# A change to a kernel

A Trainium2 kernel in Tile. Each change is traced through the code before it is run; then its result is given, and at the end why.

## The inputs

From the reference program:

~~~python
D_MODEL = 1024
BATCH = 1
SEQ = 2048
DEPTH = 1
DEC_BATCH = 8
DEC_SEQ = 4
PAST_LEN = 16384
PAGE_SIZE = 128
D_MIX = D_MODEL
GLA_HEADS = 4
GLA_DV = (D_MIX // 2) // GLA_HEADS
GLA_DK = GLA_DV // 2
GLA_KW = GLA_HEADS * GLA_DK
GLA_VW = GLA_HEADS * GLA_DV
GLA_GATE_RANK = 16
GLA_GATE_TAU = 16.0
SSD_INNER = D_MIX - GLA_VW
SSD_HEAD_DIM = 64
SSD_HEADS = SSD_INNER // SSD_HEAD_DIM
SSD_GROUPS = 2
SSD_STATE = 128
SSD_CONV = 4
SSD_CONV_CH = SSD_INNER + 2 * SSD_GROUPS * SSD_STATE
CHUNK = 64
MEM_LEN = 256
XA_HEADS = 4
XA_HEAD_DIM = D_MODEL // XA_HEADS
D_FF = -(-8 * D_MODEL // (3 * 256)) * 256
IN_SIZES = (GLA_KW, GLA_KW, GLA_VW, GLA_VW, GLA_GATE_RANK, SSD_INNER, SSD_CONV_CH, SSD_HEADS)
IN_COLS = sum(IN_SIZES)
EPS = 1e-6
kernel_name = 'hymba_gla_ssd_xmem_step'
~~~

The reference program's inputs, by name, type and shape:

~~~text
x_prompt: float32 [1, 2048, 1024]
x_sample: float32 [8, 4, 1024]
mem_prompt: float32 [1, 256, 1024]
state_gla: float32 [1, 8, 4, 64, 128]
state_ssm: float32 [1, 8, 8, 64, 128]
state_conv: float32 [1, 8, 3, 1024]
cache_mem_k: float32 [1, 8, 256, 4, 256]
cache_mem_v: float32 [1, 8, 256, 4, 256]
ln_mix_pre: float32 [1, 1024]
ln_mix_post: float32 [1, 1024]
w_in: float32 [1, 1024, 3096]
gla_gate_w2: float32 [1, 16, 256]
gla_gate_b: float32 [1, 256]
gla_norm_w: float32 [1, 128]
ssd_conv_w: float32 [1, 4, 1024]
ssd_conv_b: float32 [1, 1024]
ssd_dt_bias: float32 [1, 8]
ssd_A_log: float32 [1, 8]
ssd_D: float32 [1, 8]
ssd_norm_w: float32 [1, 512]
w_out: float32 [1, 1024, 1024]
ln_xa_pre: float32 [1, 1024]
ln_xa_post: float32 [1, 1024]
mem_norm_w: float32 [1, 1024]
w_xq: float32 [1, 1024, 1024]
w_xk: float32 [1, 1024, 1024]
w_xv: float32 [1, 1024, 1024]
w_xo: float32 [1, 1024, 1024]
ln_ffn_pre: float32 [1, 1024]
ln_ffn_post: float32 [1, 1024]
w_gate: float32 [1, 1024, 2816]
w_up: float32 [1, 1024, 2816]
w_down: float32 [1, 2816, 1024]
~~~

## The kernel

This version passes the check below. Parts that the changes do not touch are left out, as marked.

~~~python
from collections import deque
from contextlib import ExitStack
import numpy as np
import concourse.bass as bass
import concourse.tile as tile
from concourse import mybir
from concourse._compat import with_exitstack
from concourse.masks import make_identity
F32 = mybir.dt.float32
F32R = mybir.dt.float32r
I32 = mybir.dt.int32
AF = mybir.ActivationFunctionType
ALU = mybir.AluOpType
PSUM = bass.MemoryType.PSUM
P = 128
D = 1024
KT = D // P
BT = 512
CH = 128
NS = 32
NR = 8
FF = 2816
FT = FF // P
EPS = 1e-6
MEM = 256
AHEAD = 50
COLS = dict(gmix=KT, gxa=KT, gff=KT, gmem=KT, gate_b=2, glaw=1, convw=32, convb=8, dtb=8, alog=8, D=4, ssd_w=4)
def f(ap):
    return ap.bitcast(F32)
@with_exitstack
def hymba_kernel(ctx: ExitStack, tc: tile.TileContext, a: dict, o: dict, dbg: dict | None = None):
# ... lines 32 to 34 left out
    NB = seq // BT
    NCH = BT // CH
    const = ctx.enter_context(tc.tile_pool(name="const", bufs=1))
    sctx = ctx.enter_context(ExitStack())
    samp = sctx.enter_context(tc.tile_pool(name="samp", bufs=1, side="right"))
    wp = ctx.enter_context(tc.tile_pool(name="wp", bufs=2))
    small = ctx.enter_context(tc.tile_pool(name="small", bufs=4))
    acc = ctx.enter_context(tc.tile_pool(name="acc", bufs=4, space=PSUM))
    mx = ctx.enter_context(tc.tile_pool(name="mx", bufs=4, space=PSUM))
    def mxt():
        return mx.tile([P, 512], F32, name="mx")
    def acct():
        return acc.tile([P, 512], F32, name="acc")
    side, back = deque(), deque()
    def step(q):
        while q:
            try:
                next(q[0])
                return
            except StopIteration:
                q.popleft()
    def drain(q):
        while q:
            step(q)
    mixT = tc.dram_tile([P, 8, seq], F32, name="mixT")
    def cload(name, shape, src, eng=None):
        t = const.tile(shape, F32, name=name)
        (eng or nc.scalar).dma_start(out=t, in_=src)
        return t
    ident = const.tile([P, P], F32, name="ident")
    make_identity(nc, ident)
    ones = const.tile([P, P], F32, name="ones")
    nc.vector.memset(ones, 1.0)
    onesr = const.tile([P, P], F32R, name="onesr")
    nc.vector.memset(f(onesr), 1.0)
    epst = const.tile([P, 1], F32, name="epst")
    nc.vector.memset(epst, EPS)
    nhalf = const.tile([P, 8], F32, name="nhalf")
# ... lines 73 to 78 left out
    gmix, gxa, gff, gmem, gate_b, glaw, convb, dtb, alog, Dw, ssdw = (
        cv[n] for n in ("gmix", "gxa", "gff", "gmem", "gate_b", "glaw", "convb", "dtb", "alog", "D", "ssd_w"))
    convw = cv["convw"].rearrange("p (i j) -> p i j", j=4)
    last = [None]
    def wload(src, pieces=1, pool=None):
        raw = wp.tile([P, 1024], F32, name="wraw", bufs=3)
        nc.sync.dma_start(out=raw, in_=src)
        hi = (pool or wp).tile([P, 1024], F32R, name="whi")
        lo = (pool or wp).tile([P, 1024], F32R, name="wlo")
        w = 1024 // pieces
        with tc.high_priority(offset=AHEAD):
            for c in range(pieces):
                cs = slice(c * w, (c + 1) * w)
                last[0] = nc.scalar.activation(hi[:, cs], raw[:, cs], AF.Copy)
                nc.vector.tensor_tensor(lo[:, cs], raw[:, cs], f(hi)[:, cs], op=ALU.subtract)
        return raw, hi, lo
    def three(ps, wh, wl, ah, al, start, stop):
        nc.tensor.matmul(ps, lhsT=wh, rhs=ah, start=start, stop=False)
        nc.tensor.matmul(ps, lhsT=wh, rhs=al, start=False, stop=False)
        nc.tensor.matmul(ps, lhsT=wl, rhs=ah, start=False, stop=stop)
    def rstd_of(ss, n, width, rows=P, cols=1):
        ms = small.tile([P, 8], F32, name="ms")
        nc.vector.tensor_scalar(ms[:rows, :cols], ss, 1.0 / width, EPS, op0=ALU.mult, op1=ALU.add)
        rs = small.tile([P, 8], F32, name=n)
        nc.gpsimd.tensor_tensor(out=rs[:rows, :cols], in0=ms[:rows, :cols], in1=nhalf[:rows, :cols], op=ALU.pow)
        return rs
    def fold(dst, ps):
        nc.vector.tensor_copy(dst, ps[0:32])
        for g in range(1, 4):
            nc.vector.tensor_tensor(dst, ps[32 * g:32 * g + 32], dst, op=ALU.add)
    def softplus(out, ps, pl, rows, n):
        w = 8 * n
        x = pl.tile([P, 32], F32, name="spx")[:rows, :w]
        nc.vector.tensor_tensor(x.rearrange("p (c h) -> p c h", h=8), ps.rearrange("p (c h) -> p c h", h=8),
                                dtb[:rows].unsqueeze(1).broadcast_to([rows, n, 8]), op=ALU.add)
        e = pl.tile([P, 32], F32, name="spe")[:rows, :w]
        nc.scalar.activation(e, x, AF.Abs)
        nc.scalar.activation(e, e, AF.Exp, scale=-1.0)
        s = pl.tile([P, 32], F32, name="sps")[:rows, :w]
# ... lines 118 to 121 left out
        p = pl.tile([P, 32], F32, name="spp")[:rows, :w]
# ... lines 123 to 128 left out
    def logsig(out, pss, pl, w):
        t = pl.tile([P, 2, w], F32, name="lsg", bufs=1)
        for j, ps in enumerate(pss):
            nc.scalar.activation(t[:, j], ps[:, 0:w], AF.Abs, bias=gate_b[:, j:j + 1])
            nc.vector.tensor_scalar(out[:, j], ps[:, 0:w], gate_b[:, j:j + 1], 0.0, op0=ALU.add, op1=ALU.min)
        nc.scalar.activation(t, t, AF.Exp, scale=-1.0)
        nc.scalar.activation(t, t, AF.Ln, bias=1.0)
        nc.vector.tensor_tensor(out, out, t, op=ALU.subtract)
    s_xbc = samp.tile([P, 8, NR, 7], F32, name="s_xbc")
    s_z = samp.tile([P, 4, NS], F32, name="s_z")
    s_g = samp.tile([P, 4, NS], F32, name="s_g")
    s_q = samp.tile([P, 2, NS], F32, name="s_q")
    s_k = samp.tile([P, 2, NS], F32, name="s_k")
    s_sp = samp.tile([40, NS], F32, name="s_sp")
    s_v = samp.tile([NS, 512], F32, name="s_v")
    lctx = ExitStack()
    pa1 = lctx.enter_context(tc.tile_pool(name="pa1", bufs=1, reuse_waits="tile"))
    lpool = {}
    def left_pool(name):
        lpool[name] = lctx.enter_context(tc.tile_pool(name=name, bufs=1, reuse_waits="tile"))
    actx = ExitStack()
    def right_pool(name):
        return actx.enter_context(tc.tile_pool(name=name, bufs=1, side="right", reuse_waits="tile"))
# ... lines 152 to 154 left out
    def tables(name):
        tc.keep_in_program_order(nc.scalar.preload_act_table_set(name))
    xst, rbs = {}, {}
    def tokens(b):
        has_s = b == 0
        T = BT + (NS if has_s else 0)
        rb = pa1.tile([P, T], F32, name="rb")
        rcol = None
        if has_s:
            xt = pa1.tile([P, D], F32, name="xt")
            nc.scalar.dma_start(out=xt[:NS], in_=a["xs"])
            sss = small.tile([P, 8], F32, name="ss")
            nc.scalar.activation(xt[:NS], xt[:NS], AF.Square, accum_out=sss[:NS, 0:1])
            rss = rstd_of(sss[:NS, 0:1], "rs", D, rows=NS)
            dg = pa1.tile([P, P], F32, name="dg", bufs=2)
# ... lines 170 to 173 left out
            rcol = pa1.tile([P, 8], F32, name="rcol")
            nc.vector.tensor_copy(rcol[:NS, 4:5], rss[:NS, 0:1])
        ss = small.tile([P, 8], F32, name="ss")
        for i in range(4):
            if has_s:
                xt = pa.tile([P, D], F32, name=("E", "M", "lsg", "R")[i])
            else:
                xt = pa1.tile([P, D], F32, name="xt")
# ... lines 182 to 187 left out
        for i in range(4):
            dg = pa1.tile([P, P], F32, name="dg", bufs=2)
# ... lines 190 to 193 left out
    def activations(b):
        has_s = b == 0
        T = BT + (NS if has_s else 0)
        xh, xl = [], []
        sx = None
        if has_s:
            sx = pa1.tile([P, 8, NS], F32, name="sx")
# ... lines 201 to 203 left out
        if has_s:
            for c in range(4):
                t = pa.tile([P, 4, BT], F32, name=("z", "bd")[c // 2]) if c % 2 == 0 else t
# ... lines 207 to 209 left out
        for kt in range(KT):
            h = pa1.tile([P, T], F32R, name=f"xh{kt}")
            l = pa1.tile([P, T], F32R, name=f"xl{kt}")
# ... lines 213 to 218 left out
            else:
                xr = pa1.tile([P, T], F32, name="xr", bufs=2)
# ... lines 221 to 233 left out
    ahead = const.tile([P, 8], F32, name="ahead")
    nc.scalar.activation(ahead, alog, AF.Exp)
    nc.vector.tensor_scalar(ahead, ahead, -1.0, None, op0=ALU.mult)
    triu = const.tile([P, P], F32, name="triu")
    nc.gpsimd.affine_select(out=triu, in_=ones, pattern=[[1, P]], compare_op=ALU.is_ge, fill=0.0, base=0, channel_multiplier=-1)
    maski = const.tile([P, P], I32, name="maski")
    nc.vector.tensor_copy(maski, triu)
    carry = pstate.tile([P, 8, 3], F32, name="carry")
    nc.vector.memset(carry, 0.0)
    Sg = pstate.tile([P, 2, P], F32, name="Sg")
    nc.vector.memset(Sg, 0.0)
    Ss = pstate.tile([P, 512], F32, name="Ss")
    nc.vector.memset(Ss, 0.0)
    sel = pstate.tile([P, 4, 32], F32R, name="sel")
    nc.vector.memset(f(sel), 0.0)
    bsel = pstate.tile([64, 4, P], F32R, name="bsel")
# ... lines 250 to 253 left out
    bmask = pstate.tile([16, 8], F32, name="bmask")
    nc.vector.tensor_tensor(bmask, ident[:16, 0:8], ident[:16, 8:16], op=ALU.add)
    rmask = pstate.tile([P, BT], F32, name="rmask")
# ... lines 257 to 259 left out
    wqk = tc.dram_tile([2, 4, P, 2, 512], F32, name="wqk")
    wvo = tc.dram_tile([2, 4, P, 2, 512], F32, name="wvo")
    def memory():
      with ExitStack() as mctx:
        pm = mctx.enter_context(tc.tile_pool(name="pm", bufs=1, side="right"))
        def mt_(shape, name, dt=F32, bufs=1):
            return pm.tile(shape, dt, name=name, bufs=bufs)
# ... lines 267 to 269 left out
        def load(q):
            r = mt_([P, 2, MEM], "memr", bufs=2)
            nc.scalar.dma_start(out=r, in_=a["memT"][q * 2 * P:(q + 1) * 2 * P].rearrange("(k p) m -> p k m", p=P))
            raws.append(r)
        def parts(q):
            r = raws[q]
            for k in range(2):
                kt = 2 * q + k
                nc.scalar.activation(mh[:, kt], r[:, k], AF.Copy, scale=gmem[:, kt:kt + 1])
                nc.vector.scalar_tensor_tensor(ml[:, kt], r[:, k], gmem[:, kt:kt + 1], f(mh)[:, kt], op0=ALU.mult, op1=ALU.subtract)
# ... lines 280 to 305 left out
        def mload(src):
            count[0] += 1
            return wload(src, 2, None if count[0] % 2 else pm)
        def features(unit, out, u, hi, lo):
            _, wh, wl = mload(unit)
            ps = acct()
            for kt in range(KT):
                k0 = kt * P
                three(ps[:, 0:MEM], wh[:, k0:k0 + P], wl[:, k0:k0 + P], mh[:, kt], ml[:, kt], kt == 0, kt == KT - 1)
            raw = mt_([P, MEM], "kraw", bufs=2)
            nc.vector.tensor_tensor(raw, ps[:, 0:MEM], rbm, op=ALU.mult)
            nc.scalar.activation(hi[:, u % 2], raw, AF.Copy)
            nc.vector.tensor_tensor(lo[:, u % 2], raw, f(hi)[:, u % 2], op=ALU.subtract)
            nc.gpsimd.dma_start(out=out[u * P:(u + 1) * P], in_=raw)
# ... lines 320 to 332 left out
        def fold_vo(n, h, Vh, Vl):
            pss = [acct() for _ in range(2)]
            _, wh, wl = mload(a["w_xo"][n, h])
            for mt in range(2):
                for d in range(2):
                    ms = slice(mt * P, (mt + 1) * P)
                    three(pss[mt], Vh[:, d, ms], Vl[:, d, ms], wh[:, d * 512:(d + 1) * 512], wl[:, d * 512:(d + 1) * 512], d == 0, d == 1)
            for mt in range(2):
                t = mt_([P, 512], "fold", bufs=2)
                nc.scalar.copy(t, pss[mt])
                nc.gpsimd.dma_start(out=wvo[n, h][:, mt], in_=t)
# ... lines 344 to 358 left out
    def block(b):
        has_s = b == 0
        T = BT + (NS if has_s else 0)
        segs = [(0, 272), (272, 544)] if has_s else [(0, 512)]
        xh, xl, sx = xst.pop(b)
        rb, rcol = rbs.pop(b)
        def beside():
            step(side)
            for _ in range(3):
                step(back)
        def pieces(pss):
            if has_s:
                return [(pss[0][:, 0:272], 0, 272, False), (pss[1][:, 0:240], 272, 512, False), (pss[1][:, 240:272], 0, 32, True)]
            return [(pss[0], 0, 512, False)]
        def fm(u):
            _, wh, wl = w_first.pop() if w_first else wload(a["w_in_fm"][u])
            pss = [mxt() if has_s and u == 2 else acct() for _ in segs]
            for kt in range(KT):
                k0 = kt * P
                for si, (n0, n1) in enumerate(segs):
                    three(pss[si][:, :n1 - n0], wh[:, k0:k0 + P], wl[:, k0:k0 + P], xh[kt][:, n0:n1], xl[kt][:, n0:n1],
                          kt == 0, kt == KT - 1)
                if kt == 3 and u > 2:
                    step(back)
            return pieces(pss)
        def fm_narrow(u):
            raw = wp.tile([P, 1024], F32, name="wraw", bufs=3)
            nc.sync.dma_start(out=raw, in_=a["w_in_fm"][u])
            both = wp.tile([P, 1024], F32R, name="whi")
# ... lines 388 to 397 left out
        def keep(dst, pp, lo, hi, of_s):
            if has_s:
                r = rb[:, BT:T] if of_s else rb[:, lo:hi]
                if len(dst.shape) == 3:
                    pp, r = (t.rearrange("p (r t) -> p r t", t=4) for t in (pp, r))
                nc.vector.tensor_tensor(dst, pp, r, op=ALU.mult)
            else:
                nc.scalar.copy(dst, pp)
        xc_ = pa.tile([P, 8, BT], F32, name="xc")
        xc = [xc_[:, i] for i in range(8)]
        for i in range(8):
            pre = pa.tile([P, 3 + BT], F32, name="pre", bufs=2)
# ... lines 410 to 419 left out
        sp = pa.tile([40, BT], F32, name="sp")
# ... lines 421 to 431 left out
        dt = pa.tile([P, 32], F32, name="dt")
        lcl = pa.tile([P, 64], F32, name="lcl")
        lc, ll = lcl[:, 0:32], lcl[:, 32:64]
        wl_ = pa.tile([P, 64], F32, name="wl_")
        wdec, ell = wl_[:, 0:32], wl_[:, 32:64]
        lcT = pa.tile([16, BT], F32, name="lcT")
        def decays():
# ... lines 439 to 442 left out
            dA = pa.tile([P, 32], F32, name="dA")
# ... lines 444 to 453 left out
            hl = pa.tile([P, NCH, 16], F32R, name="hl")
# ... lines 455 to 463 left out
        em = pa.tile([P, 2, NCH], F32, name="em")
        el = pa.tile([P, 2, NCH], F32, name="el")
        ebl = pa.tile([P, 2, NCH], F32, name="ebl")
        bb = pa.tile([P, 4, BT], F32, name="bd")
# ... lines 468 to 490 left out
        z_ = pa.tile([P, 4, BT], F32, name="z")
# ... lines 492 to 497 left out
        if has_s:
            drain(back)
            late["pa2"] = right_pool("pa2")
            for i in range(2):
                am = late["pa2"].tile([P, 4, P], F32, name=f"attm{i}")
# ... lines 503 to 505 left out
        gt = pa2.tile([P, 4, BT], F32, name="gt")
# ... lines 507 to 514 left out
        def ssd_first(c):
            cs = slice(c * CH, (c + 1) * CH)
            R = pa.tile([16, 8, CH], F32R, name="R")
            nc.gpsimd.tensor_tensor(out=R, in0=lcT[:, cs].unsqueeze(1).broadcast_to([16, 8, CH]),
                                    in1=bmask.unsqueeze(2).broadcast_to([16, 8, CH]), op=ALU.mult)
            E = pa.tile([P, 8, CH], F32, name="E")
            M = pa.tile([P, 8, CH], F32, name="M")
# ... lines 522 to 524 left out
            xdt = pa.tile([P, 512], F32, name="xdt")
            nc.vector.tensor_tensor(v3(xdt), v3(px), dt[:, c * 8:(c + 1) * 8].unsqueeze(2).broadcast_to([P, 8, 64]), op=ALU.mult)
            xw = pa.tile([P, 512], F32, name="xw")
# ... lines 528 to 531 left out
            Bt = pa.tile([P, 256], F32, name="Bt")
# ... lines 533 to 536 left out
            cbm = pa.tile([P, 2, CH], F32, name="cbm")
# ... lines 538 to 553 left out
        def ssd_second(c, E, M, xdt, xw, Bt):
# ... lines 555 to 561 left out
            for j in range(4):
                yt = pa.tile([P, CH], F32, name="yt", bufs=2)
# ... lines 564 to 570 left out
        def chunks(first, second):
            t = first(0)
            yield
            for c in range(NCH):
                second(c, *t)
                if c + 1 < NCH:
                    t = first(c + 1)
                yield
# ... lines 579 to 581 left out
        q = pa2.tile([P, 2, BT], F32, name="q")
        k = pa2.tile([P, 2, BT], F32, name="k")
# ... lines 584 to 603 left out
        v = [pa2.tile([P, 512], F32, name=f"v{i}") for i in range(4)]
# ... lines 605 to 632 left out
        osq_ = pa.tile([P, 4, BT], F32, name="bd")
        osq = [osq_[:, i] for i in range(4)]
        def gla_first(c):
# ... lines 636 to 648 left out
            kt_ = pa2.tile([P, 256], F32, name="kt_")
            nc.scalar.copy(kt_, pk[:, 0:256])
            return am, kt_
        def gla_second(c, am, kt_):
            cs = slice(c * CH, (c + 1) * CH)
            Sp = pa2.tile([P, 2, P], F32, name="Sp")
# ... lines 655 to 681 left out
    def normed(tiles, sqs, groups, first, width, gains, b):
        pa2 = late["pa2"]
        def squares(i):
            if sqs is None:
                sq = pa2.tile([P, BT], F32, name="ysq", bufs=2)
                nc.gpsimd.tensor_tensor(out=sq, in0=tiles[i], in1=tiles[i], op=ALU.mult)
            else:
                sq = sqs[i]
            hi = pa2.tile([P, BT], F32R, name="sqh", bufs=2)
            nc.scalar.activation(hi, sq, AF.Copy)
            lo = pa2.tile([P, BT], F32R, name="sql", bufs=2)
            nc.gpsimd.tensor_tensor(out=lo, in0=sq, in1=f(hi), op=ALU.subtract)
            return hi, lo
# ... lines 695 to 705 left out
        r = pa2.tile([32, BT], F32, name="nr")
        nc.scalar.activation(r, ps[0:32], AF.Ln, scale=1.0 / width, bias=epst[0:32])
        nc.scalar.activation(r, r, AF.Exp, scale=-0.5)
        hl = pa2.tile([64, BT], F32R, name="nrhl")
# ... lines 710 to 713 left out
        for i in range(4):
# ... lines 715 to 718 left out
            mt = pa2.tile([P, BT], F32, name="mt", bufs=2)
# ... lines 720 to 728 left out
    def finish_a():
        drain(side)
        nc.scalar.dma_start(out=o["conv_p"], in_=carry)
        nc.scalar.dma_start(out=o["gla_p"], in_=Sg)
        nc.scalar.dma_start(out=o["ssm_p"], in_=Ss)
        actx.close()
# ... lines 735 to 737 left out
    def sample_mixer():
      samp2, mixS, rsel, rmk = (sm2[n] for n in ("pool", "mixS", "rsel", "rmk"))
      with ExitStack() as mctx:
        pm = mctx.enter_context(tc.tile_pool(name="sm", bufs=1, side="right", reuse_waits="tile"))
        def mt_(shape, name, dt=F32, bufs=1):
            return pm.tile(shape, dt, name=name, bufs=bufs)
# ... lines 744 to 762 left out
        def gla_state(r):
            t = mt_([P, 2, P], "Gs", bufs=2)
            nc.sync.dma_start(out=t, in_=a["state_gla"][r])
            return t
        def ssm_state(r):
            t = mt_([P, 512], "Ms", bufs=2)
            nc.sync.dma_start(out=t, in_=a["state_ssm"][r])
            return t
# ... lines 771 to 786 left out
        def sample_ssd():
# ... lines 788 to 820 left out
            R = mt_([8, 8, NS], "sR")
# ... lines 822 to 825 left out
            M = mt_([NS, 8, NS], "sM")
# ... lines 827 to 902 left out
        def sample_gla():
# ... lines 904 to 938 left out
            for h in range(4):
                nc.tensor.matmul(po[32 * h:32 * h + 32, 0:P], lhsT=am[:, h], rhs=s_v[:, h * P:(h + 1) * P], start=True, stop=False, tile_position=(0, 32 * h))
            for r in range(NR):
                qm = mt_([P, 4, NS], "gqm", bufs=2)
                nc.vector.tensor_tensor(qm, qz.rearrange("p j q t -> p (j q) t"), rmkt[:, r:r + 1].broadcast_to([P, 4, NS]), op=ALU.mult)
                Gr = gla_state(r)
                for h in range(4):
                    nc.tensor.matmul(po[32 * h:32 * h + 32, 0:P], lhsT=qm[:, h], rhs=Gr[:, h // 2], start=False, stop=r == NR - 1, tile_position=(0, 32 * h))
                yield
            ot = mt_([P, P], "got")
            ss = small.tile([P, 8], F32, name="ss")
# ... lines 950 to 974 left out
        yield
        yield from sample_ssd()
        yield from sample_gla()
    def both():
        step(side)
        step(back)
    def proj_tm(units, ah, al, s_act, done, s_done, beside=both, mid=None, last=False):
        nu = units.shape[1]
        for n in range(2):
            pss = [acct() for _ in range(4)]
            psv = mxt() if s_act else None
            def part(i, u, wh, wl):
                for kk in range(2):
                    kt = 2 * u + kk
                    three(pss[i], ah(kt, i), al(kt, i), wh[:, kk * 512:(kk + 1) * 512], wl[:, kk * 512:(kk + 1) * 512],
                          kt == 0, kt == 2 * nu - 1)
            tail = 2 if last and n == 1 else 0
            for u in range(nu - tail):
                wr, wh, wl = wload(units[n, u])
                for i in range(4):
                    part(i, u, wh, wl)
                    if i % 2 == 1:
                        beside()
                if s_act:
                    for kk in range(2):
                        kt = 2 * u + kk
                        g0 = (kt % 4) * 32
                        nc.tensor.matmul(psv[g0:g0 + 32], lhsT=s_act(kt), rhs=wr[:, kk * 512:(kk + 1) * 512], start=kt < 4,
                                         stop=kt >= 2 * nu - 4, tile_position=(0, g0))
            ends = [(u, *wload(units[n, u])[1:]) for u in range(nu - tail, nu)]
            for i in range(4):
                for u, wh, wl in ends:
                    part(i, u, wh, wl)
                done(n, i, pss[i])
            if s_act:
                s_done(n, psv)
            if n == 0 and mid:
                mid()
    def proj_fm(unit, ah, al, has_s):
        _, wh, wl = wload(unit)
        segs = [(0, 272), (272, 544)] if has_s else [(0, 512)]
        pss = [acct() for _ in segs]
        for kt in range(KT):
            k0 = kt * P
            for ps, (n0, n1) in zip(pss, segs):
                three(ps[:, :n1 - n0], wh[:, k0:k0 + P], wl[:, k0:k0 + P], ah[kt // 4][:, kt % 4, n0:n1], al[kt // 4][:, kt % 4, n0:n1],
                      kt == 0, kt == KT - 1)
        return [(ps[:, :n1 - n0], n0, n1) for ps, (n0, n1) in zip(pss, segs)]
    def norm_split(pool, parts, rows, gain, hi, lo, c0):
        hn = pool.tile([P, D], F32, name="hn")
        ss = small.tile([P, 8], F32, name="ss")
        w = D // len(parts)
        for n, p in enumerate(parts):
            nc.scalar.activation(hn[:rows, n * w:(n + 1) * w], p[:rows], AF.Square, accum_out=ss[:rows, n:n + 1])
        if len(parts) == 2:
            nc.vector.tensor_tensor(ss[:rows, 2:3], ss[:rows, 0:1], ss[:rows, 1:2], op=ALU.add)
        rs = rstd_of(ss[:rows, 2:3] if len(parts) == 2 else ss[:rows, 0:1], "rs", D, rows=rows)
        for n, p in enumerate(parts):
            nc.vector.tensor_scalar(hn[:rows, n * w:(n + 1) * w], p[:rows], rs[:rows, 0:1], None, op0=ALU.mult)
        yield
        for n in range(2):
            ps = mxt()
            for kk in range(4):
                kt = 4 * n + kk
                nc.tensor.transpose(ps[:, kk * rows:(kk + 1) * rows], hn[:rows, kt * P:(kt + 1) * P], ident[:rows, :rows])
            t = pool.tile([P, 512], F32, name="t512", bufs=2)
            tv = t[:, 0:4 * rows].rearrange("p (k t) -> p k t", t=rows)
            nc.vector.tensor_tensor(tv, ps[:, 0:4 * rows].rearrange("p (k t) -> p k t", t=rows),
                                    gain[:, 4 * n:4 * n + 4].unsqueeze(2).broadcast_to([P, 4, rows]), op=ALU.mult)
            nc.scalar.activation(hi[n][:, :, c0:c0 + rows], tv, AF.Copy)
            nc.gpsimd.tensor_tensor(out=lo[n][:, :, c0:c0 + rows], in0=tv, in1=f(hi[n])[:, :, c0:c0 + rows], op=ALU.subtract)
    def keep_half(t, ps, gain, ss):
        nc.vector.tensor_tensor(t, ps, gain, op=ALU.mult)
        nc.scalar.activation(ps, ps, AF.Square, accum_out=ss)
    def residual(parts, ss, rows, xs):
        st = small.tile([P, 8], F32, name="st", bufs=2)
        nc.vector.tensor_tensor(st[:rows, 0:1], ss[:rows, 0:1], ss[:rows, 1:2], op=ALU.add)
        rs = rstd_of(st[:rows, 0:1], "rs", D, rows=rows)
        for m, x in zip(parts, xs):
            nc.vector.scalar_tensor_tensor(m[:rows], m[:rows], rs[:rows, 0:1], x[:rows], op0=ALU.mult, op1=ALU.add)
    xctx = ExitStack()
    px = None
    def post_gain(pool, name, src, n, **kw):
        t = pool.tile([P, 512], F32, name=name, **kw)
        nc.scalar.dma_start(out=t, in_=a[src][:, n * 512:(n + 1) * 512].broadcast_to([P, 512]))
        return t
    def halves(pool):
        return [pool.tile([P, 4, BT], F32R, name="a", bufs=4) for _ in range(2)]
    def split(hi, lo, raw):
        nc.scalar.activation(hi, raw, AF.Copy)
        nc.vector.tensor_tensor(lo, raw, f(hi), op=ALU.subtract)
    tok = lambda t: (lambda kt, i: t[kt // 4][:, kt % 4, i * P:(i + 1) * P])
    half = lambda t: [t[:, 0:512], t[:, 512:1024]]
    hdst = lambda b, i, n: hX[b * BT + i * P:b * BT + (i + 1) * P, n * 512:(n + 1) * 512]
    hh, pp = {}, {}
    def end_x():
        while side:
            both()
    def x_mix(b, mid=None):
        xm = lpool["xm"]
        ah, al = halves(xm), halves(xm)
        for kt in range(KT):
            raw = xm.tile([P, BT], F32, name="raw", bufs=2)
            nc.scalar.dma_start(out=raw, in_=mixT[:, kt, b * BT:(b + 1) * BT])
            split(ah[kt // 4][:, kt % 4], al[kt // 4][:, kt % 4], raw)
        sss = [small.tile([P, 8], F32, name="sq2", bufs=8) for _ in range(4)]
        ht = [[None, None] for _ in range(4)]
        ga = {}
        ga[0] = post_gain(xm, "ga0", "ln_mix_post", 0)
        def done(n, i, ps):
            if n not in ga:
                ga[n] = post_gain(px, "ga", "ln_mix_post", n, bufs=2)
            ht[i][n] = xm.tile([P, 512], F32, name="h0", bufs=4) if n == 0 else px.tile([P, 512], F32, name="h1", bufs=4)
            keep_half(ht[i][n], ps, ga[n], sss[i][:, n:n + 1])
        proj_tm(a["w_out"], tok(ah), tok(al), None, done, None, mid=mid)
        end_x()
        if "xh" not in lpool:
            left_pool("xh")
        hh[b] = halves(lpool["xh"]), halves(lpool["xh"])
        def post():
            for i in range(4):
                x = px.tile([P, D], F32, name="x")
                nc.scalar.dma_start(out=x, in_=a["x"][b * BT + i * P:b * BT + (i + 1) * P])
                residual(ht[i], sss[i], P, half(x))
                for n in range(2):
                    nc.scalar.dma_start(out=hdst(b, i, n), in_=ht[i][n])
                yield from norm_split(px, ht[i], P, gxa, *hh[b], i * P)
                yield
        side.append(post())
    def x_scores(b):
        ph, pl = pp[b] = halves(px), halves(px)
        ah, al = hh.pop(b)
        def softmax(n, i, ps):
            sm = small.tile([P, 8], F32, name="sm")
            nm = small.tile([P, 8], F32, name="nm")
            p = px.tile([P, 2, MEM], F32, name="p", bufs=4)
            pv = ps.rearrange("p (h m) -> p h m", m=MEM)
            nc.vector.tensor_reduce(nm[:, 0:2], pv, axis=mybir.AxisListType.X, op=ALU.max, negate=True)
            for hd in range(2):
                nc.scalar.activation(p[:, hd], pv[:, hd], AF.Exp, bias=nm[:, hd:hd + 1], accum_out=sm[:, hd:hd + 1])
            nc.vector.reciprocal(sm[:, 0:2], sm[:, 0:2])
            for hd in range(2):
                nc.vector.tensor_scalar(p[:, hd], p[:, hd], sm[:, hd:hd + 1], None, op0=ALU.mult)
            def turn():
                pt = mxt()
                for j in range(4):
                    nc.tensor.transpose(pt[:, j * P:(j + 1) * P], p[:, j // 2, (j % 2) * P:(j % 2 + 1) * P], ident)
                pv = pt.rearrange("p (k t) -> p k t", t=P)
                cs = slice(i * P, (i + 1) * P)
                nc.scalar.activation(ph[n][:, :, cs], pv, AF.Copy)
                nc.vector.tensor_tensor(pl[n][:, :, cs], pv, f(ph[n])[:, :, cs], op=ALU.subtract)
                yield
            side.append(turn())
        proj_tm(wqk.rearrange("n u p k c -> n u p (k c)"), tok(ah), tok(al), None, softmax, None)
    def x_values(b):
        ph, pl = pp.pop(b)
        sss = [small.tile([P, 8], F32, name="sq2", bufs=8) for _ in range(4)]
        at = [[None, None] for _ in range(4)]
        ga = {}
        def done(n, i, ps):
            if n not in ga:
                ga[n] = post_gain(px, "ga", "ln_xa_post", n, bufs=2)
            at[i][n] = px.tile([P, 512], F32, name=("p", "h1")[n], bufs=4)
            keep_half(at[i][n], ps, ga[n], sss[i][:, n:n + 1])
        proj_tm(wvo.rearrange("n u p k c -> n u p (k c)"), tok(ph), tok(pl), None, done, None)
        end_x()
        def post():
            for i in range(4):
                x = px.tile([P, D], F32, name="x")
                for n in range(2):
                    nc.scalar.dma_start(out=half(x)[n], in_=hdst(b, i, n))
                residual(at[i], sss[i], P, half(x))
                for n in range(2):
                    nc.scalar.dma_start(out=hdst(b, i, n), in_=at[i][n])
                yield
        side.append(post())
    def s_proj(units, act, out, ss, gain):
        for n in range(2):
            ps = mxt()
            for u in range(4):
                w = ps_.tile([P, 1024], F32, name="sraw", bufs=2)
                nc.sync.dma_start(out=w, in_=units[n, u])
                for kk in range(2):
                    kt = 2 * u + kk
                    g0 = (kt % 4) * 32
                    nc.tensor.matmul(ps[g0:g0 + 32], lhsT=act[:, kt], rhs=w[:, kk * 512:(kk + 1) * 512], start=kt < 4, stop=kt >= 4,
                                     tile_position=(0, g0))
                yield
            sl = slice(n * 512, (n + 1) * 512)
            fold(out[:, sl], ps)
            if ss is not None:
                j = px.tile([P, 512], F32, name="t512", bufs=2)
                nc.scalar.activation(j[:NS], out[:, sl], AF.Square, accum_out=ss[:NS, n:n + 1])
                ga = post_gain(px, "ga", gain, n, bufs=2)
                nc.vector.tensor_tensor(out[:, sl], out[:, sl], ga[:NS], op=ALU.mult)
    def s_T(src, gain, scale):
        t = ps_.tile([P, KT, NS], F32, name="sT", bufs=2)
        ps = mxt()
        for kt in range(KT):
            nc.tensor.transpose(ps[:, kt * NS:(kt + 1) * NS], src[:, kt * P:(kt + 1) * P], ident[:NS, :NS])
        pv = ps[:, 0:KT * NS].rearrange("p (k t) -> p k t", t=NS)
        if gain is not None:
            nc.vector.tensor_tensor(t, pv, gain.unsqueeze(2).broadcast_to([P, KT, NS]), op=ALU.mult)
        else:
            nc.vector.tensor_scalar(t, pv, scale, None, op0=ALU.mult)
        return t
    sv = {}
    ps_ = None
    def samples():
        nonlocal ps_
        yield from sample_mixer()
        if "mixS" in dbg:
            nc.sync.dma_start(out=dbg["mixS"], in_=sm2["mixS"])
        ps_ = xctx.enter_context(tc.tile_pool(name="ps", bufs=1, side="right", reuse_waits="tile"))
        for st in (s_mix, s_query, s_attend, s_out):
            yield from st()
    def s_mix():
        m = ps_.tile([NS, D], F32, name="s_h")
        ss = small.tile([P, 8], F32, name="s_sq", bufs=1)
        yield from s_proj(a["w_out"], sm2["mixS"], m, ss, "ln_mix_post")
        x = ps_.tile([NS, D], F32, name="s_x")
        nc.scalar.dma_start(out=x, in_=a["xs"])
        residual([m], ss, NS, [x])
        hn = ps_.tile([NS, D], F32, name="s_x")
        ss = small.tile([P, 8], F32, name="ss")
# ... lines 1200 to 1206 left out
    def s_query():
        q = ps_.tile([NS, D], F32, name="s_x")
        yield from s_proj(a["w_xq"], sv["hT"], q, None, None)
        yield
        sv["qT"] = s_T(q, None, 1.0 / 16)
        yield
    def s_attend():
        q = sv["qT"]
        psc = mxt()
        for r in range(NR):
            qm = ps_.tile([P, KT, NS], F32, name="sqm", bufs=1)
            nc.vector.tensor_tensor(qm, q, sm2["rmk"][:, r].rearrange("p s t -> p (s t)").unsqueeze(1).broadcast_to([P, KT, NS]), op=ALU.mult)
            for kt in range(KT):
                hd = kt // 2
                if kt % 4 == 0:
                    kr = ps_.tile([P, 4, MEM], F32, name="sraw", bufs=2)
# ... lines 1223 to 1227 left out
        nm = small.tile([P, 8], F32, name="nm")
        sm = small.tile([P, 8], F32, name="sm")
        nc.vector.tensor_reduce(nm[:, 0:1], psc[:, 0:MEM], axis=mybir.AxisListType.X, op=ALU.max, negate=True)
        p = ps_.tile([P, MEM], F32, name="sp_", bufs=1)
# ... lines 1232 to 1238 left out
        pT = ps_.tile([P, 8, NS], F32, name="spT", bufs=1)
# ... lines 1240 to 1242 left out
        for r in range(NR):
            pm_ = ps_.tile([P, 8, NS], F32, name="sqm", bufs=1)
            nc.vector.tensor_tensor(pm_, pT, sm2["rmk"][:, r].rearrange("p s t -> p (s t)").unsqueeze(1).broadcast_to([P, 8, NS]), op=ALU.mult)
            for mt in range(2):
                vr = ps_.tile([P, D], F32, name="sraw", bufs=2)
                nc.sync.dma_start(out=vr, in_=a["cache_v"][r][:, mt])
                for hd in range(4):
                    nc.tensor.matmul(po[32 * hd:32 * hd + 32, 0:256], lhsT=pm_[:, 4 * mt + hd], rhs=vr[:, hd * 256:(hd + 1) * 256],
                                     start=r == 0 and mt == 0, stop=r == NR - 1 and mt == 1, tile_position=(0, 32 * hd))
                yield
        ot = ps_.tile([P, MEM], F32, name="sp_", bufs=1)
# ... lines 1254 to 1258 left out
        so = ps_.tile([P, KT, NS], F32, name="sT", bufs=2)
# ... lines 1260 to 1262 left out
    def s_out():
        m = ps_.tile([NS, D], F32, name="s_x")
        ss = small.tile([P, 8], F32, name="s_sq", bufs=1)
        yield from s_proj(a["w_xo"], sv["oT"], m, ss, "ln_xa_post")
        residual([m], ss, NS, [sv["h"]])
        nc.scalar.dma_start(out=hXs, in_=m)
        yield
    fh = {}
    pf1 = None
    def hload(pool, b, i):
        rows = P if i < 4 else NS
        h = pool.tile([P, D], F32, name="h")
        nc.scalar.dma_start(out=h[:rows], in_=hX[b * BT + i * P:b * BT + (i + 1) * P] if i < 4 else hXs)
        return h, rows
    def f_norm(b):
        fh[b] = [[pf1.tile([P, 4, BT + NS], F32R, name="hf", bufs=4) for _ in range(2)] for _ in range(2)]
        for i in range(5 if b == 0 else 4):
            h, rows = hload(pf1, b, i)
            yield from norm_split(pf1, [h], rows, gff, *fh[b], i * P)
            yield
    def open_x():
        nonlocal px
        finish_a()
        samp2 = sctx.enter_context(tc.tile_pool(name="samp2", bufs=1, side="right"))
        sm2["pool"] = samp2
        sm2["mixS"] = samp2.tile([P, 8, NS], F32, name="mixS")
        sm2["rsel"] = samp2.tile([NS, NR], F32, name="rsel")
        sm2["rmk"] = samp2.tile([P, NR, NR, 4], F32, name="rmk")
        px = xctx.enter_context(tc.tile_pool(name="px", bufs=1, side="right", reuse_waits="tile"))
        back.append(samples())
    x_mix(0, open_x)
    for b in range(NB):
        end_x()
        x_scores(b)
        if b < NB - 1:
            x_mix(b + 1)
        else:
            end_x()
            drain(back)
            lctx.close()
            pf1 = ctx.enter_context(tc.tile_pool(name="pf1", bufs=1, reuse_waits="tile"))
            back.append(f_norm(0))
            step(back)
        x_values(b)
    drain(side)
    drain(back)
    xctx.close()
    sctx.close()
    pf = ctx.enter_context(tc.tile_pool(name="pf", bufs=1, side="right", reuse_waits="tile"))
    ga_ff = pf.tile([P, D], F32, name="ga_ff")
    nc.scalar.dma_start(out=ga_ff, in_=a["ln_ffn_post"].broadcast_to([P, D]))
    def fblock(b):
        has_s = b == 0
        n_t = 5 if has_s else 4
        hh, hl = fh.pop(b)
        gh, gl = [], []
        s_f = pf.tile([P, FT, NS], F32, name="s_f") if has_s else None
        for t in range(FT):
            if t % 4 == 0:
                n = min(4, FT - t)
                both = pf.tile([P, 4, BT + NS], F32R, name="a", bufs=11)
                gh.append(both)
                gl.append(pf.tile([P, 4, BT + NS], F32R, name="a", bufs=11) if n == 4 else None)
            pg = proj_fm(a["w_gate"][t], hh, hl, has_s)
            pu = proj_fm(a["w_up"][t], hh, hl, has_s)
            q = t // 4
            hi, lo = (gh[q][:, t % 4], gl[q][:, t % 4]) if gl[q] is not None else (gh[q][:, t % 4], gh[q][:, 2 + t % 4])
            for (g_, n0, n1), (u_, _, _) in zip(pg, pu):
                s = pf1.tile([P, 512], F32, name="t512", bufs=2)[:, :n1 - n0]
# ... lines 1332 to 1335 left out
                if n1 == BT + NS:
                    nc.gpsimd.tensor_copy(s_f[:, t], s[:, BT - n0:])
        def hip(kt, i):
            return gh[kt // 4][:, kt % 4, i * P:(i + 1) * P]
        def lop(kt, i):
            if gl[kt // 4] is None:
                return gh[kt // 4][:, 2 + kt % 4, i * P:(i + 1) * P]
            return gl[kt // 4][:, kt % 4, i * P:(i + 1) * P]
        final = b == NB - 1
        if not final:
            side.append(f_norm(b + 1))
            step(side)
        m = [pf.tile([P, D], F32, name="m", bufs=5) for _ in range(n_t)]
        sss = [small.tile([P, 8], F32, name="sq2", bufs=8) for _ in range(n_t)]
        hs = {}
        if final:
            for i in range(4):
                t = f(pf1.tile([P, 4, BT + NS], F32R, name="hf", bufs=4)).rearrange("p k t -> p (k t)")[:, 0:D]
                nc.scalar.dma_start(out=t, in_=hX[b * BT + i * P:b * BT + (i + 1) * P])
                hs[i] = t
        def finish(i):
            h, rows = (hs[i], P) if final else hload(pf, b, i)
            residual([m[i]], sss[i], rows, [h])
            nc.scalar.dma_start(out=o["y"][b * BT + i * P:b * BT + (i + 1) * P] if i < 4 else o["ys"], in_=m[i][:rows])
        def done(n, i, ps):
            keep_half(half(m[i])[n], ps, half(ga_ff)[n], sss[i][:, n:n + 1])
            if final and n == 1:
                finish(i)
        def s_done(n, ps):
            t = half(m[4])[n][:NS]
            fold(t, ps)
            j = pf1.tile([P, 512], F32, name="t512", bufs=2)
            nc.scalar.activation(j[:NS], t, AF.Square, accum_out=sss[4][:NS, n:n + 1])
            nc.vector.tensor_tensor(t, t, half(ga_ff)[n][:NS], op=ALU.mult)
        proj_tm(a["w_down"], hip, lop, (lambda kt: s_f[:, kt]) if has_s else None, done, s_done, last=final)
        drain(side)
        if not final:
            for i in range(n_t):
                finish(i)
    for b in range(NB):
        fblock(b)
def _fm(w):
    k, n = w.shape
    return np.ascontiguousarray(w.reshape(k // P, P, n // P, P).transpose(2, 1, 0, 3)).reshape(n // P, P, k)
def _tm(w):
    k, n = w.shape
    return np.ascontiguousarray(w.reshape(k // 256, 2, P, n // 512, 512).transpose(3, 0, 2, 1, 4)).reshape(n // 512, k // 256, P, 1024)
def _cols(g):
    return np.ascontiguousarray(g.reshape(-1, P).T)
def layout(i):
# ... lines 1386 to 1393 left out
    cols = {
        "gmix": _cols(i["ln_mix_pre"][0]), "gxa": _cols(i["ln_xa_pre"][0]), "gff": _cols(i["ln_ffn_pre"][0]), "gmem": _cols(i["mem_norm_w"][0]),
        "gate_b": _cols(i["gla_gate_b"][0]), "glaw": i["gla_norm_w"][0].reshape(P, 1),
        "convw": i["ssd_conv_w"][0].reshape(4, 8, P).transpose(2, 1, 0).reshape(P, 32), "convb": _cols(i["ssd_conv_b"][0]),
# ... lines 1398 to 1400 left out
    return {
# ... lines 1402 to 1411 left out
        "gla_gate_w2": i["gla_gate_w2"][0],
        "w_out": _tm(i["w_out"][0]), "w_xq": _tm(i["w_xq"][0]), "w_xqT": _tm(np.ascontiguousarray(i["w_xq"][0].T)), "w_xk": _fm(i["w_xk"][0]), "w_xv": _fm(i["w_xv"][0]),
        "w_xo": _tm(i["w_xo"][0]), "w_gate": _fm(i["w_gate"][0]), "w_up": _fm(i["w_up"][0]), "w_down": _tm(i["w_down"][0]),
    }
def out_shapes(seq):
    return {
        "y": (seq, D), "ys": (NS, D), "gla_p": (P, 2, P), "ssm_p": (P, 512), "conv_p": (P, 8, 3), "mk": (D, MEM), "mv": (D, MEM),
        "gla_s": (NR, P, 2, P), "ssm_s": (NR, P, 512), "conv_s": (P, 8, NR, 3),
    }
def unlay(r, seq):
    return (
        r["y"].reshape(1, seq, D), r["ys"].reshape(NR, 4, D),
        r["gla_p"].transpose(1, 0, 2).reshape(1, 1, 4, 64, P), r["ssm_p"].T.reshape(1, 1, 8, 64, P),
        r["conv_p"].transpose(2, 1, 0).reshape(1, 1, 3, D), r["mk"].T.reshape(1, 1, MEM, 4, 256), r["mv"].T.reshape(1, 1, MEM, 4, 256),
        r["gla_s"].transpose(0, 2, 1, 3).reshape(1, NR, 4, 64, P), r["ssm_s"].transpose(0, 2, 1).reshape(1, NR, 8, 64, P),
        r["conv_s"].transpose(2, 3, 1, 0).reshape(1, NR, 3, D),
    )
def kernel(**inputs):
# ... lines 1430 to 1435 left out
    for name, v in layout(inputs).items():
        arr = np.ascontiguousarray(v)
        arrays[f"in_{name}_dram"] = arr
        ins[name] = nc.dram_tensor(f"in_{name}_dram", arr.shape, mybir.dt.from_np(arr.dtype), kind="ExternalInput").ap()
    for name, shape in out_shapes(seq).items():
        outs[name] = nc.dram_tensor(f"out_{name}_dram", shape, F32, kind="ExternalOutput").ap()
# ... lines 1442 to 1447 left out
~~~

## The check

Each version is built for the chip and then run in the instruction-level simulator with its race detector on. The run must end, and the outputs must be finite and agree with the reference within bounds. A version can fail by a data race, a semaphore race, a deadlock, NaN or inf, wrong values, a read of memory that it has not written, or a refusal by the build. The simulator fills memory that was never written with NaN and refuses most reads of bytes that still belong to an earlier tile. Tile gives a tile its slot at its first write; tiles of one tag take their slots in the order in which the code first writes them, while other ready work may be reordered; a deadlock over slots is found when the kernel is built.

## Change 1, to the kernel above

~~~diff
--- before.py
+++ after.py
@@ -975,26 +975,25 @@
         yield
         yield from sample_ssd()
         yield from sample_gla()
-    def both():
-        step(side)
-        step(back)
-    def proj_tm(units, ah, al, s_act, done, s_done, beside=both, mid=None, last=False):
+    WHOLE = ((0, (0, 1, 2, 3)), (1, (0, 1, 2, 3)))
+    def proj_tm(units, ah, al, done, s_act=None, s_done=None, plan=WHOLE, mid=None, last=False):
         nu = units.shape[1]
-        for n in range(2):
-            pss = [acct() for _ in range(4)]
+        for k, (n, tiles) in enumerate(plan):
+            pss = {i: acct() for i in tiles}
             psv = mxt() if s_act else None
             def part(i, u, wh, wl):
                 for kk in range(2):
                     kt = 2 * u + kk
                     three(pss[i], ah(kt, i), al(kt, i), wh[:, kk * 512:(kk + 1) * 512], wl[:, kk * 512:(kk + 1) * 512],
                           kt == 0, kt == 2 * nu - 1)
-            tail = 2 if last and n == 1 else 0
+            tail = 2 if last and k == len(plan) - 1 else 0
             for u in range(nu - tail):
                 wr, wh, wl = wload(units[n, u])
-                for i in range(4):
+                for i in tiles:
                     part(i, u, wh, wl)
                     if i % 2 == 1:
-                        beside()
+                        step(side)
+                        step(back)
                 if s_act:
                     for kk in range(2):
                         kt = 2 * u + kk
@@ -1002,13 +1001,13 @@
                         nc.tensor.matmul(psv[g0:g0 + 32], lhsT=s_act(kt), rhs=wr[:, kk * 512:(kk + 1) * 512], start=kt < 4,
                                          stop=kt >= 2 * nu - 4, tile_position=(0, g0))
             ends = [(u, *wload(units[n, u])[1:]) for u in range(nu - tail, nu)]
-            for i in range(4):
+            for i in tiles:
                 for u, wh, wl in ends:
                     part(i, u, wh, wl)
                 done(n, i, pss[i])
             if s_act:
                 s_done(n, psv)
-            if n == 0 and mid:
+            if k == 0 and mid:
                 mid()
     def proj_fm(unit, ah, al, has_s):
         _, wh, wl = wload(unit)
@@ -1069,7 +1068,8 @@
     hh, pp = {}, {}
     def end_x():
         while side:
-            both()
+            step(side)
+            step(back)
     def x_mix(b, mid=None):
         xm = lpool["xm"]
         ah, al = halves(xm), halves(xm)
@@ -1086,21 +1086,22 @@
                 ga[n] = post_gain(px, "ga", "ln_mix_post", n, bufs=2)
             ht[i][n] = xm.tile([P, 512], F32, name="h0", bufs=4) if n == 0 else px.tile([P, 512], F32, name="h1", bufs=4)
             keep_half(ht[i][n], ps, ga[n], sss[i][:, n:n + 1])
-        proj_tm(a["w_out"], tok(ah), tok(al), None, done, None, mid=mid)
-        end_x()
-        if "xh" not in lpool:
-            left_pool("xh")
-        hh[b] = halves(lpool["xh"]), halves(lpool["xh"])
-        def post():
-            for i in range(4):
-                x = px.tile([P, D], F32, name="x")
-                nc.scalar.dma_start(out=x, in_=a["x"][b * BT + i * P:b * BT + (i + 1) * P])
-                residual(ht[i], sss[i], P, half(x))
-                for n in range(2):
-                    nc.scalar.dma_start(out=hdst(b, i, n), in_=ht[i][n])
-                yield from norm_split(px, ht[i], P, gxa, *hh[b], i * P)
-                yield
-        side.append(post())
+            if n == 1:
+                side.append(post(i))
+        def post(i):
+            if b not in hh:
+                if "xh" not in lpool:
+                    left_pool("xh")
+                hh[b] = halves(lpool["xh"]), halves(lpool["xh"])
+            x = px.tile([P, D], F32, name="x")
+            nc.scalar.dma_start(out=x, in_=a["x"][b * BT + i * P:b * BT + (i + 1) * P])
+            residual(ht[i], sss[i], P, half(x))
+            for n in range(2):
+                nc.scalar.dma_start(out=hdst(b, i, n), in_=ht[i][n])
+            yield from norm_split(px, ht[i], P, gxa, *hh[b], i * P)
+            yield
+        plan = ((0, (0, 1, 2, 3)), (1, (0, 1)), (1, (2, 3))) if b == 0 else WHOLE
+        proj_tm(a["w_out"], tok(ah), tok(al), done, plan=plan, mid=mid)
     def x_scores(b):
         ph, pl = pp[b] = halves(px), halves(px)
         ah, al = hh.pop(b)
@@ -1125,7 +1126,8 @@
                 nc.vector.tensor_tensor(pl[n][:, :, cs], pv, f(ph[n])[:, :, cs], op=ALU.subtract)
                 yield
             side.append(turn())
-        proj_tm(wqk.rearrange("n u p k c -> n u p (k c)"), tok(ah), tok(al), None, softmax, None)
+        plan = ((0, (0, 1)), (0, (2, 3)), (1, (0, 1, 2, 3))) if b == 0 else WHOLE
+        proj_tm(wqk.rearrange("n u p k c -> n u p (k c)"), tok(ah), tok(al), softmax, plan=plan)
     def x_values(b):
         ph, pl = pp.pop(b)
         sss = [small.tile([P, 8], F32, name="sq2", bufs=8) for _ in range(4)]
@@ -1136,18 +1138,17 @@
                 ga[n] = post_gain(px, "ga", "ln_xa_post", n, bufs=2)
             at[i][n] = px.tile([P, 512], F32, name=("p", "h1")[n], bufs=4)
             keep_half(at[i][n], ps, ga[n], sss[i][:, n:n + 1])
-        proj_tm(wvo.rearrange("n u p k c -> n u p (k c)"), tok(ph), tok(pl), None, done, None)
-        end_x()
-        def post():
-            for i in range(4):
-                x = px.tile([P, D], F32, name="x")
-                for n in range(2):
-                    nc.scalar.dma_start(out=half(x)[n], in_=hdst(b, i, n))
-                residual(at[i], sss[i], P, half(x))
-                for n in range(2):
-                    nc.scalar.dma_start(out=hdst(b, i, n), in_=at[i][n])
-                yield
-        side.append(post())
+            if n == 1:
+                side.append(post(i))
+        def post(i):
+            x = px.tile([P, D], F32, name="x")
+            for m in range(2):
+                nc.scalar.dma_start(out=half(x)[m], in_=hdst(b, i, m))
+            residual(at[i], sss[i], P, half(x))
+            for m in range(2):
+                nc.scalar.dma_start(out=hdst(b, i, m), in_=at[i][m])
+            yield
+        proj_tm(wvo.rearrange("n u p k c -> n u p (k c)"), tok(ph), tok(pl), done)
     def s_proj(units, act, out, ss, gain):
         for n in range(2):
             ps = mxt()
@@ -1289,11 +1290,13 @@
         sm2["rsel"] = samp2.tile([NS, NR], F32, name="rsel")
         sm2["rmk"] = samp2.tile([P, NR, NR, 4], F32, name="rmk")
         px = xctx.enter_context(tc.tile_pool(name="px", bufs=1, side="right", reuse_waits="tile"))
-        back.append(samples())
     x_mix(0, open_x)
     for b in range(NB):
-        end_x()
+        while len(side) > (2 if b == 0 else 0):
+            step(side)
         x_scores(b)
+        if b == 0:
+            back.append(samples())
         if b < NB - 1:
             x_mix(b + 1)
         else:
@@ -1367,7 +1370,7 @@
             j = pf1.tile([P, 512], F32, name="t512", bufs=2)
             nc.scalar.activation(j[:NS], t, AF.Square, accum_out=sss[4][:NS, n:n + 1])
             nc.vector.tensor_tensor(t, t, half(ga_ff)[n][:NS], op=ALU.mult)
-        proj_tm(a["w_down"], hip, lop, (lambda kt: s_f[:, kt]) if has_s else None, done, s_done, last=final)
+        proj_tm(a["w_down"], hip, lop, done, (lambda kt: s_f[:, kt]) if has_s else None, s_done, last=final)
         drain(side)
         if not final:
             for i in range(n_t):
~~~

### Trace

1. Hunks in order.
   - `proj_tm`: new signature and `plan`. `pss` becomes a dict over `tiles`, taking `acc` banks (bufs=4). There is one `step(side)` and `step(back)` per odd tile, and `mid` fires at `k == 0`.
   - `end_x`: the same two steps, inlined.
   - `x_mix`: `post` becomes per-tile `post(i)`, appended in `done` at `n == 1`. `hh[b]` (pool `xh`, tag `a`, bufs=4) is made lazily inside `post`. The plan for b=0 splits half 1 into (0,1) and (2,3).
   - `x_scores`: the plan for b=0 splits half 0 into (0,1) and (2,3).
   - `x_values`: per-tile `post(i)` on `px` tags `x`, `p`, `h1`; the preceding `end_x()` is gone, and so is the one in `x_mix`.
   - `open_x`: `samples()` is no longer appended there.
   - Main loop: `while len(side) > (2 if b == 0 else 0): step(side)`, with `samples()` queued after `x_scores(0)`.
   - `fblock`: call arguments reordered.

2. `proj_tm` banks. For b=0 in `x_mix`, the three entries take 4, 2 and 2 `acc` banks. In `x_scores` they take 2, 2 and 4. Each group starts at `kt == 0` and stops at `kt == 7` (nu = 1024/256 = 4), one bank per tile of 512 fp32. The Trainium skill's PSUM page limits one matmul output to one 2 KiB bank, and 512 fp32 is exactly that. `done` reads each bank before its tile is dropped. A half weight is loaded twice, from the same `units[n, u]`, so the sums are complete. Nothing is left open here.

3. Call arguments. `proj_tm(a["w_down"], hip, lop, done, (lambda ...) ..., s_done, last=final)` matches `(units, ah, al, done, s_act, s_done)`. With `WHOLE`, `tail` is 2 at k=1, which is n=1 as before. The other calls leave `s_act` None, so `psv` is None. These bind correctly.

4. `x_mix(0, open_x)`, side queue by hand. After k=0, `mid` runs `finish_a`, which drains `side`, then opens `px`. At k=1 (tiles 0,1) `side` is empty. Its `done` calls append post(0) and post(1), and `ga[1]` and `h1` come from `px`, already open. At k=2 (tiles 2,3) only i=3 is odd, so four steps occur, u=0..3:
   - u=0: post(0) starts. `0 not in hh`, so `xh` is opened and four tiles H0..H3 are made; it runs to the yield inside `norm_split`.
   - u=1: post(0) writes columns 0:128 of H0..H3 and yields.
   - u=2: post(0) is popped, and the loop in `step` goes on to post(1)'s first part.
   - u=3: post(1) writes columns 128:256.

   Then post(2) and post(3) are appended, so `side` = [post(1), post(2), post(3)].

5. The main loop at b=0: len is 3, above 2. One `step` pops the exhausted post(1) and starts post(2). `0 in hh` still holds, and `*hh[b]` is bound to H0..H3 as the call to `norm_split` is made. Len is now 2 and the loop ends. post(3) has not started.

6. `x_scores(0)` begins with `ah, al = hh.pop(b)`, so `ah, al` are H0..H3 and key 0 is gone. Who writes columns 384:512 of H0..H3 for tile 3? At k=0 (tiles 0,1) there are four steps:
   - u=0: post(2) writes columns 256:384 of H0..H3, since its arguments were bound earlier.
   - u=1: post(2) is popped and post(3) runs its first line, `if b not in hh:`. With b=0 this is true after the pop. `"xh"` is in `lpool`, so only `hh[b] = halves(lpool["xh"]), halves(lpool["xh"])` runs, making four new tiles N0..N3.
   - u=2: post(3) writes columns 384:512 of N0..N3, through `hi[n][:, :, c0:c0 + rows]` and the `lo` line, c0 = 384.
   - u=3: post(3) is popped and the queue is empty.

7. At k=1 of `x_scores(0)`, tiles are (2,3) and half is 0. `part(3, u, ...)` reads `ah(kt, 3)` and `al(kt, 3)`, that is `t[kt // 4][:, kt % 4, 384:512]` of H0..H3. The only writers of H0..H3 are post(0), post(1) and post(2), covering columns 0:384. No printed line writes 384:512 of those tiles. This happens on every schedule, because it is fixed while the Python generators run.

8. Does a deadlock over the `xh` slots come before that? N0..N3 need the four slots of tag `a`, which H0..H3 keep until the `x_scores` matmuls of k=2 have read them. Those matmuls need `acc` banks, `whi`/`wlo`, and earlier `softmax` reads. The blocked work is post(3)'s `hi`/`lo` writes, holding two `t512` slots of `px`; its `mx` banks are freed by the `tensor_tensor` into `t512`. The `turn` generators use `mxt()`, `p` and `px` tag `a`, none held by post(3). So the later matmuls can go ahead as ready work, H0..H3 are released, and N0..N3 then get slots. No cycle appears, though the wait is long and points against program order. A build deadlock stays a lesser possibility.

9. What do the unwritten bytes hold? `xh` is pushed on the left side after `xm`, once `actx` has been closed on the right. The slots may cover bytes of older pools or fresh memory; the left-out pool lines prevent a precise map.

10. Remaining places.
    - For b≥1 the loop empties `side` before `hh.pop(b)`, so all four posts find their key.
    - `x_values(0)` without `end_x`: the four turns of half 1 are stepped within `x_mix(1)`, 16 steps against about 5 needed, before `pp.pop(0)` readers. Posts of `x_mix(1)` (about 9 steps) finish within the 16 steps of `x_values(0)`, before `h1` is taken again at n=1.
    - In `x_values`, `m` replaces `n` inside `post`, with no clash.
    - `samples()` starts after `sm2` and `px` exist.

    None of these adds a fault.

11. Weighing: the certain fault is step 7, tile 3 of block 0 reading columns 384:512 that went to replacement tiles after `hh.pop(0)`. It is met at the first `part(3, ...)` of `x_scores(0)`. A slot deadlock at build is possible but not shown. The forecast is a read of memory not written for that tile.

Verdict before the run: it reads memory that it has not written, or goes out of bounds (chance of passing: 3 in 100).

### Result

The version read memory that it had not written, or went out of bounds.

~~~text
RuntimeError: Attempt to read data for sbuf tensor a_8712 (id: 1173) accessed memory that's potentially conflicting with
  - attm0_2380 (line 502, id: 305)
~~~

## Trying a fix

Steps 6 and 7 found this fault. `a_8712` (id 1173) is likely one of H0..H3, whose unwritten columns 384:512 still belong to `attm0_2380` (line 502, id 305). A repair must give all four posts of a block one set of tiles, so `done` should bind it before `hh.pop(b)`.

~~~diff
--- before.py
+++ after.py
@@ -1088,10 +1088,10 @@
             keep_half(ht[i][n], ps, ga[n], sss[i][:, n:n + 1])
             if n == 1:
-                side.append(post(i))
-        def post(i):
-            if b not in hh:
-                if "xh" not in lpool:
-                    left_pool("xh")
-                hh[b] = halves(lpool["xh"]), halves(lpool["xh"])
+                if b not in hh:
+                    if "xh" not in lpool:
+                        left_pool("xh")
+                    hh[b] = halves(lpool["xh"]), halves(lpool["xh"])
+                side.append(post(i, hh[b]))
+        def post(i, dst):
             x = px.tile([P, D], F32, name="x")
             nc.scalar.dma_start(out=x, in_=a["x"][b * BT + i * P:b * BT + (i + 1) * P])
@@ -1099,5 +1099,5 @@
             for n in range(2):
                 nc.scalar.dma_start(out=hdst(b, i, n), in_=ht[i][n])
-            yield from norm_split(px, ht[i], P, gxa, *hh[b], i * P)
+            yield from norm_split(px, ht[i], P, gxa, *dst, i * P)
             yield
         plan = ((0, (0, 1, 2, 3)), (1, (0, 1)), (1, (2, 3))) if b == 0 else WHOLE
~~~

All four posts now carry the same tiles, and post(3) writes columns 384:512 by the third of the four steps at k=0 of `x_scores(0)`, before k=1 reads them. Pool `xh` opens slightly earlier, after `px`, with its size unchanged, so space should hold. The remaining risk is a second fault in the delayed posts or `samples()` that this read hid; the step counts and the tags `h1`, `p` and `sq2` show none. Chance of passing: 87 in 100.

The patched version passed the check.

The pass confirms that binding one set of tiles in `done` and handing it to `post(i, dst)` cures the fault; it was not run on a chip. That the first message meant H0..H3 was a guess from the name, which the pass supports. The patch keeps the plan, the per-tile posts and the late queueing of `samples()`. It gives up only the making of `hh[b]` inside `post`. Both hunks were run together, and neither alone.

## Why change 1 failed

A generator's arguments are bound when it is called, but its body, with the test `if b not in hh:`, runs only at the first `step`. That is Python's behaviour, seen in the code; the refusal of another tile's bytes is the stated check.

Before the change, `x_mix` made `hh[b]` before it appended `post()`, and `end_x()` emptied `side` before the pop in `x_scores`.

A chip would be harmed too (not run): by the code, the attention scores of the last 128 tokens of block 0 would be computed from leftover bytes.

The trace in hindsight. The forecast before the first run was right, and steps 5 to 7 decided it. Recounting gives the same order, the same columns and four steps per two-tile entry. Step 10's 16 steps against about 5, and about 9 for the posts of `x_mix(1)`, also hold.

Step 9's "`xh` is pushed on the left side after `xm`" stands although the line opening `xm` is left out: `x_mix` reads `lpool["xm"]` before any `post(i)` can call `left_pool("xh")`. Step 9 left open which bytes the slots cover, and the result settles that doubt: they overlapped an older tile. It also settles step 8's, since a read was reached and so no slot deadlock stopped the build. The patched version passed, so the check found no second fault in what the patch keeps.

To carry over. When work is made lazy and deferred in generators, check every "create if the key is missing" test against every `pop` of that key that can run while some generator has not yet reached its test.
